# A change to a kernel

A Trainium2 kernel in Tile. Each change is traced through the code before it is run; then its result is given, and at the end why.

## The inputs

From the reference program:

~~~python
D_MODEL = 1024
BATCH = 1
SEQ = 512
DEPTH = 2
CTX_LEN = 256
GRID_W = 64
D_FF = 2816
N_MOD = 9
EPS = 1e-6
ROPE_BASE = 10000.0
Q_BLOCK = 128
MLA_HEADS = 8
MLA_NOPE = 64
MLA_ROPE = 32
MLA_V = 64
MLA_Q_LORA = 384
MLA_KV_LORA = 256
CONV_CH = 512
CONV_WIDTH = 31
HEAD_DIM = 64
GQA_HEADS = 8
GQA_KV_HEADS = 2
NA_HEADS = 8
WIN_H = 8
WIN_W = 16
EVEN_KV_COLS = MLA_KV_LORA + MLA_ROPE
EVEN_CONV_OFF = EVEN_KV_COLS + MLA_Q_LORA
EVEN_COLS = EVEN_CONV_OFF + 2 * CONV_CH
GQA_KV_W = GQA_KV_HEADS * HEAD_DIM
GQA_Q_W = GQA_HEADS * HEAD_DIM
NA_W = NA_HEADS * HEAD_DIM
ODD_KV_COLS = 2 * GQA_KV_W + 2 * NA_W
ODD_COLS = ODD_KV_COLS + GQA_Q_W + NA_W
MIX_OUT = MLA_HEADS * MLA_V + CONV_CH
kernel_name = "hybrid_conv_mla_gqa_natten_dit_block"
_drawn_inputs = setup_inputs
def setup_inputs(seed: int = 0) -> dict:
    key = jax.random.key(seed)
    k_x, k_c, k_ctx, k_cc, k_layers = jax.random.split(key, 5)
    inputs = {
        "x": jax.random.normal(k_x, (BATCH, SEQ, D_MODEL), jnp.float32),
        "c": jax.random.normal(k_c, (BATCH, D_MODEL), jnp.float32),
        "ctx": jax.random.normal(k_ctx, (BATCH, CTX_LEN, D_MODEL), jnp.float32),
        "c_ctx": jax.random.normal(k_cc, (D_MODEL,), jnp.float32),
    }
    layer_keys = jax.random.split(k_layers, DEPTH)
    for i in range(DEPTH):
        inputs.update(_layer_params(layer_keys[i], i))
    return inputs
def setup_inputs(seed=0):
    import zlib
    import numpy as np
    out = dict(_drawn_inputs(seed))
    spreads = {}
    factors = {'ctx': 3.265,
     'l0_mod_b': 3.49,
     'l0_ffn1_norm': 8.0,
     'l0_mix_norm': 8.0,
     'l0_mla_q_norm': 8.0,
     'l0_mla_w_uq': 3.418,
     'l0_mla_kv_norm': 8.0,
     'l0_mla_q_gain': 8.0,
     'l0_mla_k_gain': 8.0,
     'l0_conv_glu_b': 29.136,
     'l0_conv_dw_b': 30.141,
     'l0_conv_ln_g': 41.557,
     'l0_conv_ln_b': 38.529,
     'l0_ffn2_norm': 8.0,
     'l1_mod_b': 4.047,
     'l1_ffn1_norm': 8.0,
     'l1_mix_norm': 8.0,
     'l1_gqa_q_gain': 26.163,
     'l1_gqa_k_gain': 8.0,
     'l1_na_q_gain': 8.0,
     'l1_na_k_gain': 8.0,
     'l1_na_rpb': 57.869,
     'l1_ffn2_norm': 31.92}
    for name, (base, spread) in spreads.items():
        noise = np.random.default_rng([zlib.crc32(name.encode()), seed]).standard_normal(out[name].shape)
        drawn = base * np.exp(spread * noise) if base else spread * noise
        out[name] = __import__('jax').numpy.asarray(drawn.astype(out[name].dtype))
    for name, factor in factors.items():
        out[name] = (out[name] * factor).astype(out[name].dtype)
    return out
~~~

## The kernel

This version passes the check below. Parts that the changes do not touch are left out, as marked.

~~~python
from contextlib import ExitStack
import numpy as np
import concourse.bass as bass
import concourse.tile as tile
from concourse import mybir
F32 = mybir.dt.float32
F32R = mybir.dt.float32r
I32 = mybir.dt.int32
AF = mybir.ActivationFunctionType
ALU = mybir.AluOpType
AX = mybir.AxisListType
D = 1024
DFF = 2816
NF = DFF // 128
NL = 512
NC = 256
NT = NL + NC
EPS = 1e-6
CHUNKS = (8, 7, 7)
AREA = 1544
AREA_A = 1536
AREA_D = 1626
AREA_E = 1566
YW = NL + NC + 45
CW = NL + NC + 15
C1 = NL + 15
MLA_SCALE = 96.0 ** -0.5
HD_SCALE = 64.0 ** -0.5
NEG = -1.0e30
# ... lines 30 to 39 stand in the diff
QN_E = lambda nc: nc.vector
PRE = ()
PRE1 = ()
NKE = lambda nc: nc.vector
OORD = (0, 1, 4, 2, 5, 3, 6, 7)
OSP1 = ((6, 4), (6, 7), (7, 2))
GS = 0
GT = 5
QTV = True
ROPE_E = lambda nc, i: nc.vector
LR, LT, LV = 2, 4, 7
ORD = "SLTXRHMUVB"
HD = 0
FIRST = 98
NLATE = 2
D0 = 4
RBD = 4
RBW = 1
EVQ = ((1, 3), (1, 2, 3, 4, 5), (1, 3))
NS0 = (0, 0, 1, 1)
EVB = (1, 1)
NQA = ()
BA = 1
SPLIT = (1, 1, 2, 4)
QUART = (3, 4, 6, 7)
QUART6 = (2, 4, 5, 6)
_COLS = {}
def _cols():
    if _COLS:
        return _COLS
    off = 0
    for name, n in (
        ("modb0", 72), ("nrm0", 24), ("selv", 2), ("modb1", 72), ("nrm1", 24), ("sel", 8),
        ("kvg", 2), ("qg", 3), ("gq96", 1), ("gk96", 1), ("glub", 8), ("dw", 124), ("dwb", 4),
        ("lng", 4), ("lnb", 4), ("gkr", 32), ("gqr", 32),
        ("gqq", 64), ("gqk", 64),
        ("ident", 128),
    ):
        _COLS[name] = (off, n)
        off += n
    _COLS["_n"] = (off, 0)
    return _COLS
class Kern:
    def __init__(self, tc, es, ins, out, dbg=None):
# ... lines 84 to 101 left out
        self.st = pool("st", 8)
# ... lines 103 to 107 left out
        cols = _cols()
        self.sT = self.cbt()[:, 0:256].rearrange("p (k n) -> p k n", n=32)
        nc.sync.dma_start(self.sT, ins["cT"])
        nc.scalar.activation(self.sT, self.sT, AF.Silu)
        self.small = const.tile([128, cols["_n"][0]], F32, name="small")
        self.small0 = const.tile([128, FIRST], F32, name="small0")
        nc.scalar.dma_start(self.small0, ins["small"][:, :FIRST])
        self.sl = pool("sl", 1)
        self.rb = const.tile([128, NT], F32, name="rb")
        self.acc = const.tile([128, NT], F32, name="acc")
# ... lines 118 to 127 left out
        self.nagq = const.tile([128, 64], F32, name="nagq")
        self.evflip = 0
    def col(self, name):
        o, n = _cols()[name]
        return self.small0[:, o:o + n] if o < FIRST else self.small[:, o:o + n]
# ... lines 133 to 138 left out
    def rows(self, tags, w, n=8, per=2):
        if isinstance(tags, str):
            tags = [tags + str(i) for i in range(4)]
        ts = [self.area(t) for t in tags[:(n + per - 1) // per]]
        return [ts[i // per][:, (i % per) * w:(i % per + 1) * w] for i in range(n)]
    def t768(self):
        return self.tmp.tile([128, CW + 1], F32, name=self.nm("t"), tag="t")[:, :NT]
    def cbt(self):
        return self.cbp.tile([128, 2048], F32, name=self.nm("cb"), tag="cb")
    def mt(self):
        return self.mr.tile([128, 1024], F32, name=self.nm("m"), tag="m")
    def stat(self, n):
        if n <= 8:
            return self.sts.tile([128, 8], F32, name=self.nm("sm"), tag="sm")[:, :n]
        return self.st.tile([128, 48], F32, name=self.nm("st"), tag="st")[:, :n]
# ... lines 154 to 162 left out
    def mm(self, out, l, r, st, sp):
        self.nc.tensor.matmul(out, l.bitcast(F32R), r.bitcast(F32R), start=st, stop=sp)
    def mmf(self, out, l, r, st, sp):
        self.nc.tensor.matmul(out, l, r, start=st, stop=sp)
# ... lines 167 to 174 left out
    def unit(self, src, n, pin=lambda i: i, r=None):
        r = self.raw(src, n) if r is None else r
        hi = self.ws.tile([128, 1024], F32R, name=self.nm("wh"), tag="wh")[:, :n]
        lo = self.ws.tile([128, 1024], F32R, name=self.nm("wl"), tag="wl")[:, :n]
        pin(self.nc.scalar.copy(hi, r))
        pin(self.nc.vector.tensor_tensor(lo, r, hi.bitcast(F32), op=ALU.subtract))
        return hi, lo
# ... lines 182 to 189 left out
    def split(self, hi, lo, src, he="act"):
        hr = hi.bitcast(F32R)
        if he == "act":
            self.nc.scalar.copy(hr, src)
        elif he == "pool":
            self.pcopy(hr, src)
        else:
            self.nc.vector.tensor_copy(hr, src)
        self.tt(lo.bitcast(F32R), src, hi, ALU.subtract)
    def rstd(self, ss, n, inv_n, mul=None, pin=lambda i: i, bits=False):
# ... lines 200 to 206 left out
        for sl, iv in inv_n:
            pin(nc.vector.tensor_scalar(sl(v), sl(ss), iv, EPS, op0=ALU.mult, op1=ALU.add))
        if bits:
            pin(nc.vector.tensor_scalar(s.bitcast(I32), v.bitcast(I32), 1, None, op0=ALU.logical_shift_right))
            pin(nc.vector.tensor_scalar(r.bitcast(I32), s.bitcast(I32), -1.0, float(0x5f3759df), op0=ALU.mult, op1=ALU.add))
# ... lines 212 to 214 left out
        for _ in range(3 if bits else 1):
            pin(nc.vector.scalar_tensor_tensor(t, r, -0.5, v, op0=ALU.mult, op1=ALU.mult))
            pin(nc.vector.tensor_tensor(t, t, r, op=ALU.mult))
            pin(nc.vector.scalar_tensor_tensor(r, t, 1.5, r, op0=ALU.add, op1=ALU.mult))
# ... lines 219 to 221 left out
    def rb_from_acc(self, inv_n, nt, t0=0):
        for f in self.rb_steps(inv_n, nt, lambda i: i, self.t768, t0):
            f()
    def rb_steps(self, inv_n, nt, pin, buf, t0=0):
# ... lines 226 to 234 left out
        def f1():
            r = self.rstd(c["ps"][:, :k], k, inv_n, None, pin, True)
            c["dg"] = buf()[:, :nt]
            pin(nc.vector.tensor_tensor(c["dg"].rearrange("p (t n) -> p t n", n=128), self.col("ident").unsqueeze(1).broadcast_to((128, k, 128)),
# ... lines 239 to 244 left out
        st = [f0, f1]
        for a in range(0, nt, 512):
            b = min(nt, a + 512)
            st += [lambda a=a, b=b: f2(a, b), lambda a=a, b=b: f3(a, b)]
        return st
    def mod_unit(self):
        nc = self.nc
        L, m = self.mq[0]
# ... lines 253 to 265 left out
        self.msb = self.t768()
        nc.vector.tensor_copy(self.msb[:, :256], self.mps[:, 0:256])
    def mod_end(self):
        L = m = 0
        msb = self.msb
        p2 = self.p1()
        for b in range(2):
            self.mmf(p2[:, b * 8:b * 8 + 8], msb[:, b * 128:(b + 1) * 128], self.col("sel"), True, True)
        o = self.mod[L][:, m * 8:(m + 1) * 8, :].rearrange("p (c b) v -> p b c v", c=4)
        mb = self.col(f"modb{L}")[:, m * 8:(m + 1) * 8].rearrange("p (c b) -> p b c", c=4)
        self.tt(o, p2[:, :16].rearrange("p (b c v) -> p b c v", b=2, c=4),
                mb.unsqueeze(3).broadcast_to((128, 2, 4, 2)), ALU.add)
    def mod_col(self, f, u):
        nc = self.nc
        pin = self.pin
# ... lines 281 to 284 left out
        m = self.t768()[:, 0:128]
        self.mcol = {**getattr(self, "mcol", {}), f: m}
        pin(nc.vector.tensor_copy(m, p[:, 0:128]))
    def mod_sel(self, f):
        nc = self.nc
        pin = self.pin
        m = self.mcol.pop(f)
        q = self.p1()[:, 0:2]
        pin(nc.tensor.matmul(q, m, self.col("selv"), start=True, stop=True))
        pin(nc.vector.tensor_scalar(self.am[:, f, :], q, self.b1[:, f:f + 1], self.col("nrm0")[:, f:f + 1], op0=ALU.add, op1=ALU.mult))
    def mod_dve(self):
        nc = self.nc
        if self.cb is None:
            self.cb = self.cbt()
            nc.sync.dma_start(self.cb, self.I["cB"])
            nc.scalar.activation(self.cb, self.cb, AF.Silu)
        L, m = self.mq[0]
        nv = self.mv(L, m)
        f = m * 8 + self.mk
        u = self.mt()
        nc.sync.dma_start(u, self.I[f"modt{L}"][f - 16 * (L == 0)])
        for v in range(nv):
            o = u
            if v < nv - 1:
                o = self.tmp.tile([128, CW + 1], F32, name=self.nm("t"), tag="t")[:, :512].bitcast(mybir.dt.bfloat16)
# ... lines 310 to 312 left out
        if self.mk == 8:
# ... lines 314 to 316 left out
            self.tt(o, o, self.col(f"modb{L}")[:, m * 8:(m + 1) * 8].unsqueeze(2).broadcast_to((128, 8, nv)), ALU.add)
# ... lines 318 to 323 left out
        while (L, m) in self.mq:
            self.mod_dve()
    def set_am(self, L, j, m):
        g = self.col(f"nrm{L}")[:, j * 8:(j + 1) * 8].unsqueeze(2).broadcast_to((128, 8, 2))
        nv = self.mv(L, m)
        self.stt(self.am[:, :, :nv], self.mod[L][:, m * 8:(m + 1) * 8, :nv], 1.0, g[:, :, :nv], ALU.add, ALU.mult)
    def segs(self, lat_only):
        return ((0, NL, 0),) if lat_only else ((0, NL, 0), (NL, NT, 1))
    def sq_acc(self, d, b, a=0, pin=lambda i: i):
# ... lines 333 to 336 left out
        else:
            t = self.t768()[:, :b - a]
            pin(self.nc.scalar.activation(t, x, AF.Square))
            self.tt(acc, acc, t, ALU.add, self.nc.gpsimd)
    def prep(self, d, lat_only, pin=None):
        for a, b, v in self.segs(lat_only):
            s = self.am[:, d, v:v + 1]
            if pin:
                hi, x = self.xh[d][:, a:b], self.xv[d][:, a:b]
                pin(self.nc.scalar.activation(hi.bitcast(F32R), x, AF.Copy, scale=s))
                pin(self.nc.vector.scalar_tensor_tensor(self.xl[d][:, a:b].bitcast(F32R), x, s, hi, op0=ALU.mult, op1=ALU.subtract))
                continue
            self.pcopy(self.xh[d][:, a:b].bitcast(F32R), self.xv[d][:, a:b], s)
            self.stt(self.xl[d][:, a:b].bitcast(F32R), self.xv[d][:, a:b], s, self.xh[d][:, a:b], ALU.mult, ALU.subtract)
    def prep_rows(self, lat_only):
        W = 514 if lat_only else 770
        self.xh = self.rows("B", W)
        self.xl = self.rows("C", W)
    def prep_shift(self, L, m, lat_only):
        W = 514 if lat_only else 770
        sh = self.mod[L][:, m * 8:(m + 1) * 8, :]
        for d in range(8):
            sd = sh[:, d, 0:1].broadcast_to((128, 2)) if lat_only else sh[:, d, :]
            self.split(self.xh[d][:, W - 2:W], self.xl[d][:, W - 2:W], sd, "dve")
    def shift_cols(self, L, m):
        xs = self.xs4.rearrange("p (k s v) -> p k s v", k=8, s=2)
        self.split(xs[:, :, 0, :], xs[:, :, 1, :], self.mod[L][:, m * 8:(m + 1) * 8, :], "dve")
    def ffn(self, win, wout, lat_only, after, mid=None, late=None, fill=(), raws=(), split=None):
        nc = self.nc
        nt = NL if lat_only else NT
# ... lines 367 to 375 left out
        rb = self.rb_steps(1.0 / D, nt, lambda i: i, self.t768)
        rb = rb[:1] + [None] * RBW + rb[1:]
        off = 0
        d0 = 8 if split is None else D0
# ... lines 380 to 389 left out
        def product(u):
# ... lines 391 to 395 left out
            if u < n_late:
                kept.append((u, w))
# ... lines 398 to 407 left out
        def head():
# ... lines 409 to 412 left out
            for u in range(2):
                kept.append((u, ws[u]))
# ... lines 415 to 432 left out
        def gate_mul(j, pin=lambda i: i):
            r = []
            for u in (2 * j, 2 * j + 1):
                r.append(self.t768())
                pin(nc.vector.tensor_tensor(r2(r[-1]), v2(pt[u]), r2(self.rb), op=ALU.mult))
            return r
        def gate(j, h, l, su=None):
            pg, pu = pt[2 * j], pt[2 * j + 1]
            w2 = self.stat(4)
            for p, o in ((pg, 0), (pu, 2)):
                if 2 * j + o // 2 < n_late:
                    nc.vector.tensor_reduce(w2[:, o:o + 2], p[:, 768:772].rearrange("p (s v) -> p v s", s=2), axis=AX.X, op=ALU.add)
# ... lines 445 to 447 left out
            for a, b, v in self.segs(lat_only):
                nc.scalar.activation(sg[:, a:b], sg[:, a:b], AF.Silu, bias=w2[:, v:v + 1])
                self.stt(up[:, a:b], up[:, a:b], w2[:, 2 + v:3 + v], sg[:, a:b], ALU.add, ALU.mult)
            self.split(h, l, up[:, :nt])
        def back(d, hh, hl, n, og):
# ... lines 453 to 460 left out
            for a, b, o in og:
                v = int(a == NL)
                self.stt(self.xv[d][:, a:b], p[:, o:o + b - a], self.hg[:, d, v:v + 1], self.xv[d][:, a:b], ALU.mult, ALU.add)
        n_late = NLATE if late else 0
        u = j = 0
        if late:
            head()
            rb = [f for f in self.rb_steps(1.0 / D, nt, self.pin, self.t768)]
            tiny = lambda u, a, b: lambda: [shift_mm(u, k) for k in range(a, b)]
            hooks = {0: fill[4:6], 1: fill[6:] + rb[:1], 2: [self.mod_end, late[2], rb[1], late[3]], 4: [tiny(0, 0, 4)], 5: [tiny(0, 4, 8)] + rb[2:4],
                     6: [tiny(1, 0, 4)] + rb[4:], 7: [tiny(1, 4, 8), lambda: su.append(gate_mul(0, self.pin))]}
# ... lines 472 to 484 left out
        for ci, n in enumerate(CHUNKS):
            hh = self.rows(self.HA, nt, n)
            hl = self.rows("E", nt, n)
# ... lines 488 to 496 left out
            for d in range(8):
                if not (last and d > 5):
                    self.bg()
                if last and d >= d0:
                    back(d, hh, hl, n, og[:1])
                    split(d, 0)
# ... lines 503 to 506 left out
            if last and d0 < 8:
                for d in range(d0, 8):
                    back(d, hh, hl, n, og[1:])
                    split(d, 1)
# ... lines 511 to 514 left out
    def mix_rows(self):
        self.hh = self.rows("B", NT)
        self.hl = self.rows("C", NT)
    def mix_h(self, L, m, segs):
        for d in range(8):
            t = self.t768()
            hh, hl = self.hh[d], self.hl[d]
            for a, b, v in segs:
                self.stt(t[:, a:b], self.xv[d][:, a:b], self.am[:, d, v:v + 1], self.rb[:, a:b], ALU.mult, ALU.mult)
            for a, b, v in segs:
                sh = self.mod[L][:, m * 8 + d, v:v + 1]
                self.nc.scalar.activation(hh[:, a:b].bitcast(F32R), t[:, a:b], AF.Identity, bias=sh)
                self.stt(hl[:, a:b].bitcast(F32R), t[:, a:b], sh, hh[:, a:b], ALU.add, ALU.subtract)
    def sweep(self, src, off, N, kper, tiles, first=None, mid=None):
# ... lines 529 to 540 left out
        for k in range(0, 8, kper):
            kn = min(kper, 8 - k)
            kept.append((k, kn, self.unit(src[:, off + k * N:off + (k + kn) * N], kn * N)))
# ... lines 544 to 550 left out
    def up_tile(self, ps, hi, lo, t, ws, c0, N):
        n = len(ws)
        ts = slice(t * 128, (t + 1) * 128)
        for k in range(n):
            wh, wl = ws[k]
            for j, (h, w) in enumerate(((hi, wh), (lo, wh), (hi, wl))):
                self.mm(ps[:, :N], h[k][:, ts], w[:, c0:c0 + N], k == 0 and j == 0, k == n - 1 and j == 2)
    def pin(self, ins):
        self.tc.keep_in_program_order(ins)
    def flow(self, items, wo, pre):
        nc = self.nc
        pin = self.pin
        st = {}
        later = []
        bias = {}
        put = []
        N = len(items)
        for i in range(N + LV):
            for o in ORD:
                if o == "B" and i + BA < N or o == "S" and i == 0:
                    for b in range(0 if o == "S" else i + BA, i + BA + (o == "B")):
                        if b not in bias:
                            bias[b] = items[b][4]() if len(items[b]) > 4 else None
# ... lines 574 to 576 left out
                elif o == "T" and LT <= i < N + LT:
                    P, _, m = st[i - LT]
                    pt = self.pdb()
                    for k in range(m // 128):
                        ks = slice(k * 128, (k + 1) * 128)
                        pin(nc.tensor.transpose(pt[:, ks], P[:, ks], self.col("ident")))
                    PT = self.t768()
                    pin(nc.scalar.copy(PT[:, :m], pt[:, :m]))
                    st[i - LT] = PT
                elif o == "R" and LR <= i < N + LR:
                    P, sm, m = st[i - LR]
# ... lines 588 to 590 left out
                elif o == "M" and i < N:
                    if bias[i] is not None:
                        pin(nc.vector.tensor_tensor(ps[:, 0:256], ps[:, 0:256], bias.pop(i), op=ALU.add))
                    nm = self.stat(1)
                    pin(nc.vector.tensor_reduce(nm, ps[:, :n], axis=AX.X, op=ALU.max, negate=True))
                    P = self.t768()
                    sm = self.stat(1)
                    pin(nc.scalar.activation(P[:, :n], ps[:, :n], AF.Exp, bias=nm, accum_out=sm))
                    st[i] = (P, sm, n)
                elif o == "V" and i >= LV:
                    put.append(items[i - LV][2](st.pop(i - LV)))
# ... lines 602 to 610 left out
                elif o == "U" and i in pre:
                    self.pre.append(self.unit(wo[len(self.pre)], 1024, pin))
# ... lines 613 to 617 left out
    def pair_values(self, PT, second, col, v0, v1):
        self.PTs.append(PT)
# ... lines 620 to 624 left out
        for kt in range(n):
            for i, v in enumerate((v0[kt], v1[kt])):
                self.pin(self.nc.tensor.matmul(self.po[i * 64:(i + 1) * 64, col:col + 128], v,
# ... lines 628 to 642 left out
    def rope_tables(self, gname, cname, n, h):
        T = self.t768()[:, :4 * n * h].rearrange("p (i t j) -> p i t j", i=4, t=n)
        g = self.col(gname)
        tb = self.t768()[:, :2 * n * h]
# ... lines 647 to 653 left out
    def conv_unit(self, c):
        nc = self.nc
        pp = []
        for gu in range(2):
            wh, wl = self.unit(self.I["wconv"][c * 2 + gu], 1024)
            p = self.pd()
            pp.append(p)
            for k in range(8):
                ks = slice(k * 128, (k + 1) * 128)
                for i, (w, x) in enumerate(((wh, self.hh), (wh, self.hl), (wl, self.hh))):
                    for a, b in ((0, 512), (512, 768)):
                        self.mm(p[:, a:b], w[:, ks], x[k][:, a:b], k == 0 and i == 0, k == 7 and i == 2)
        sg = self.t768()
        gb = self.col("glub")
        nc.scalar.activation(sg, pp[1][:, :768], AF.Sigmoid, bias=gb[:, 4 + c:5 + c])
        yl = self.yb[c][:, 15:527].rearrange("p (r w) -> p w r", r=8)
        self.stt(yl, pp[0][:, 0:512].rearrange("p (w r) -> p w r", r=8), gb[:, c:c + 1],
                 sg[:, 0:512].rearrange("p (w r) -> p w r", r=8), ALU.add, ALU.mult)
        self.stt(self.yb[c][:, 15 + C1:15 + C1 + NC], pp[0][:, 512:768], gb[:, c:c + 1], sg[:, 512:768], ALU.add, ALU.mult)
    def conv_fan(self, c, Y):
        nc = self.nc
        y = self.yb[c]
        n = CW + 28
        for s in range(4):
            for g in range(4):
                m = min(n, YW - s)
                e = (nc.sync, nc.scalar)[(s + g) % 2]
                e.dma_start(Y[g][32 * s:32 * s + 32, 0:m], y[32 * g:32 * g + 32, s:s + m])
    def conv_mm(self, c, Y):
        nc = self.nc
        wd = self.mt()
        nc.sync.dma_start(wd, self.I["wdw"][PEC.index(c)])
        p = self.pd()
        for j in range(8):
            for a, b, o in LNREG:
                for g in range(4):
                    nc.tensor.matmul(p[32 * g:32 * g + 32, a:b], wd[:, j * 128 + 32 * g:j * 128 + 32 * g + 32],
                                     Y[g][:, o + 4 * j:o + 4 * j + b - a], start=j == 0, stop=j == 7, tile_position=(0, 32 * g))
        for a, b, o in LNREG:
            nc.scalar.activation(self.cv[c][:, o:o + b - a], p[:, a:b], AF.Identity, bias=self.col("dwb")[:, c:c + 1])
    def conv_taps(self, c, lo, hi, pin=lambda i: i):
        nc = self.nc
        y = self.yb[c]
        cv = self.cv[c]
        dw = self.col("dw")[:, c * 31:(c + 1) * 31]
        for w in range(lo, hi):
            yw = y[:, w:w + CW]
            if w == 0:
                pin(nc.scalar.activation(cv, yw, AF.Identity, bias=self.col("dwb")[:, c:c + 1], scale=dw[:, 0:1]))
            else:
                pin(nc.vector.scalar_tensor_tensor(cv, yw, dw[:, w:w + 1], cv, op0=ALU.mult, op1=ALU.add))
    def conv_ln(self):
        nc = self.nc
        pin = self.pin
        cv = self.cv
        def centre(c):
            for a, b, o in LNREG:
                y = cv[c][:, o:o + b - a]
                pin(nc.vector.tensor_tensor(y, y, self.rb[:, a:b], op=ALU.add))
        def sq(c):
            t = self.acc if c == 0 else self.mt()
            for a, b, o in LNREG:
                pin(nc.scalar.activation(t[:, a:b], cv[c][:, o:o + b - a], AF.Square))
            if c:
                pin(nc.gpsimd.tensor_tensor(self.acc, self.acc, t[:, :NT], op=ALU.add))
        def scale(c):
            for a, b, o in LNREG:
                y = cv[c][:, o:o + b - a]
                pin(nc.vector.tensor_tensor(y, y, self.rb[:, a:b], op=ALU.mult))
        rb = self.rb_steps(1.0 / 512, NT, pin, self.mt)
        mm = lambda i: (rb[i](), rb[i + 1])[1]
        st = [lambda c=c: (lambda: centre(c)) for c in range(4)]
        st += [lambda c=c: sq(c) for c in range(4)]
        st += [lambda: mm(0), lambda: mm(2), lambda: mm(4)]
        st += [lambda c=c: scale(c) for c in range(4)]
# ... lines 729 to 752 stand in the diff
        self.cv = self.rows(["D2", "D3"], CW, 4)
        E0, E1, E2 = (self.area(n) for n in ("E0", "E1", "E2"))
        natB = [E0[:, 384 * t:384 * (t + 1)] for t in range(4)] + [E1[:, 384 * t:384 * (t + 1)] for t in range(2)]
        natA = [E1[:, 768 + 256 * t:1024 + 256 * t] for t in range(3)] + [E2[:, 256 * t:256 * (t + 1)] for t in range(3)]
        kr = E2[:, 768:960].rearrange("p (t n) -> p t n", t=6)
        Y = [self.area(n)[:, :CW + 28] for n in ("A0", "A1", "A2", "A3")]
        for a in Y:
            nc.gpsimd.memset(a[96:128, CW + 27:CW + 28], 0.0)
        for c in range(4):
            for a, b in ((0, 15), (527, 542), (YW - 15, YW)):
                nc.vector.memset(self.yb[c][:, a:b], 0.0)
        self.tt(self.gcomb[:, :], self.col("gq96"), self.col("gk96"), ALU.mult)
        pt = self.sweep(self.I["wA"], 0, 288, 3, range(6), 4)
        sA = self.stat(12)
        for t in range(6):
            nc.vector.tensor_copy(natA[t], pt[t][:, 0:256])
            nc.vector.tensor_copy(kr[:, t, :], pt[t][:, 256:288])
            junk = self.t768()
            nc.scalar.activation(junk[:, :256], pt[t][:, 0:256], AF.Square, accum_out=sA[:, 2 * t:2 * t + 1])
            nc.scalar.activation(junk[:, 256:288], pt[t][:, 256:288], AF.Square, accum_out=sA[:, 2 * t + 1:2 * t + 2])
        v2 = lambda a, i: a.rearrange("p (t i) -> p t i", i=2)[:, :, i]
        rA = self.rstd(sA, 12, [(lambda a: v2(a, 0), 1.0 / 256), (lambda a: v2(a, 1), 1.0 / 32)])
        for t in range(6):
            self.pcopy(natA[t], natA[t], rA[:, 2 * t:2 * t + 1])
        self.conv_unit(0)
        self.conv_unit(1)
        self.conv_fan(1, Y)
        self.conv_unit(2)
        self.conv_unit(3)
        self.conv_mm(1, Y)
# ... lines 783 to 785 left out
        for t in range(6):
            (nc.scalar.copy if EVB[0] else nc.vector.tensor_copy)(natB[t], pt[t])
            junk = self.t768()
            nc.scalar.activation(junk[:, :384], pt[t], AF.Square, accum_out=sB[:, t:t + 1])
        rB = self.rstd(sB, 6, 1.0 / 384)
        for t in range(6):
            nc.scalar.activation(natB[t], natB[t], AF.Copy, scale=rB[:, t:t + 1])
# ... lines 793 to 797 left out
        for k, (hi, lo) in enumerate(((X[:, 0:1024], X[:, 1024:2048]), (E3[:, 0:1024], self.mt()))):
            r = self.raw(self.I["wukv"][k], 1024)
            self.split(hi, lo, r)
            wk.append((hi, lo))
        cq6 = self.rows("B", NT, 6)
        ck4 = self.rows(["B3", "C3"], NT, 4)
        ckh, ckl = ck4[:2], ck4[2:]
        cqh, cql = cq6[:3], cq6[3:]
        def lora_t(nat, hi, lo, n, gn):
            for k in range(n):
                p = self.pd()
                for t in range(6):
                    nc.tensor.transpose(p[:, t * 128:(t + 1) * 128], nat[t][:, k * 128:(k + 1) * 128], self.col("ident"))
                g = self.col(gn)[:, k:k + 1]
                nc.scalar.activation(hi[k].bitcast(F32R), p[:, :768], AF.Copy, scale=g)
                self.stt(lo[k].bitcast(F32R), p[:, :768], g, hi[k], ALU.mult, ALU.subtract)
# ... lines 814 to 817 left out
        K = [hv(a[:, i * 768:(i + 1) * 768]) for a in Ka for i in range(2)]
        h8 = lambda a: a.rearrange("p (h e) -> p h e", h=8)
        self.tt(kr, kr, v2(rA, 1).unsqueeze(2).broadcast_to((128, 6, 32)), ALU.mult)
        gk = self.col("gkr")
        self.tt(kr[:, 4:6, :], kr[:, 4:6, :], gk.unsqueeze(1).broadcast_to((128, 2, 32)), ALU.mult)
        T = self.rope_tables("gkr", "ropem", 4, 16)
        tm = [self.t768()[:, 0:64].rearrange("p (t j) -> p t j", t=4) for _ in range(4)]
# ... lines 825 to 827 left out
        self.tt(x1, tm[0], tm[1], ALU.subtract)
        self.tt(x2, tm[2], tm[3], ALU.add)
        for t in range(6):
            self.evac(K[t][:, :, 64:96], kr[:, t, :].unsqueeze(1).broadcast_to((128, 8, 32)))
        Qa = [self.area(n)[:, 0:1536] for n in ("E0", "E1", "C2")]
        Q = [hv(a[:, i * 768:(i + 1) * 768]) for a in Qa for i in range(2)]
        ws = [self.unit(self.I["wuq"][k], 768) for k in range(3)]
        T = self.rope_tables("gqr", "ropem", 4, 16)
        gq = self.col("gqr")
        for u in range(3):
# ... lines 838 to 840 left out
            for i in range(2):
# ... lines 842 to 847 left out
                sq = self.t768()
                nc.scalar.activation(sq, p[:, 0:768], AF.Square)
                nc.vector.tensor_reduce(sQ[:, i * 8:i * 8 + 8], h8(sq[:, 0:512]), axis=AX.X, op=ALU.add)
                nc.vector.tensor_reduce(sQ[:, 16 + i * 8:24 + i * 8], h8(sq[:, 512:768]), axis=AX.X, op=ALU.add)
# ... lines 852 to 858 left out
            tm = [self.t768()[:, 0:512].rearrange("p (t h s j) -> p t h s j", t=2, h=8, s=2) for _ in range(2)]
# ... lines 860 to 863 left out
            self.tt(qr[:, :, :, 0:16], tm[0][:, :, :, 0, :], tm[0][:, :, :, 1, :], ALU.subtract)
            self.tt(qr[:, :, :, 16:32], tm[1][:, :, :, 0, :], tm[1][:, :, :, 1, :], ALU.add)
            self.tt(qn, qn, rv(rQ[:, 0:16], 64), ALU.mult, nc.gpsimd if QNP[u] else None)
        V = self.rows("C", 512, 6, 3)
        Kp = [a.rearrange("p (t h e) -> p t h e", t=2, e=96) for a in Ka]
        for t in range(6):
# ... lines 870 to 875 left out
            sq = self.t768()
# ... lines 877 to 879 left out
            nc.vector.tensor_reduce(sK[:, i * 8:i * 8 + 8], h8(sq[:, 0:512]), axis=AX.X, op=ALU.add)
            if i:
                rK = self.rstd(sK, 16, 1.0 / 64)
                kn = Kp[t // 2][:, :, :, 0:64]
                self.tt(kn, kn, rK.rearrange("p (t h) -> p t h", t=2).unsqueeze(3).broadcast_to((128, 2, 8, 64)), ALU.mult, QN_E(nc))
        for c in (0, 2):
            self.conv_taps(c, 0, 31)
        bufs = [self.rows(t, NT, 4) for t in (["B0", "B1"], ["B3", "C3"], ["E2", "E3"])]
        def quarter(h, j, pin=self.pin):
            kth, ktl, qth, qtl = (b[0:96, :] for b in bufs[h % 3])
            p = (self.p1() if pin == self.pin else self.pd())[0:96, 0:384]
            nat, hi, lo = (K, kth, ktl) if j < 2 else (Q, qth, qtl)
            t0 = (j % 2) * 3
            cs = slice(t0 * 128, t0 * 128 + 384)
            hi, lo = hi[:, cs], lo[:, cs]
            for t in range(3):
                pin(nc.tensor.transpose(p[:, t * 128:(t + 1) * 128], nat[t0 + t][:, h, :], self.col("ident")))
            g = self.gcomb[0:96, :] if j < 2 else self.ones[0:96, 0:1]
            if HI_ACT:
                pin(nc.scalar.activation(hi.bitcast(F32R), p, AF.Copy, scale=g))
            else:
                pin(nc.vector.tensor_scalar(hi.bitcast(F32R), p, g, None, op0=ALU.mult))
            f = lambda: pin(nc.vector.scalar_tensor_tensor(lo.bitcast(F32R), p, g, hi, op0=ALU.mult, op1=ALU.subtract))
            if pin == self.pin and LO_LATER:
                return f
            f()
        mu = self.pd()
        for a, b, o in LNREG:
            for c in range(4):
                nc.tensor.matmul(mu[:, a:b], self.ones, self.cv[c][:, o:o + b - a], start=c == 0, stop=c == 3)
        nc.scalar.activation(self.rb, mu[:, 0:NT], AF.Copy, scale=-1.0 / 512)
# ... lines 911 to 916 stand in the diff
            if j > 1:
                if 0 not in orow:
                    orow[0] = self.rows(["E2", "E3"], NT, 4)
                hi, lo = orow[0][j - 2], orow[0][j]
            else:
                hi, lo = self.rows([("D0", "D1")[j]], NT, 2)
            pin(nc.scalar.copy(hi.bitcast(F32R), O[j]))
            pin(nc.vector.tensor_tensor(lo.bitcast(F32R), O[j], hi, op=ALU.subtract))
            return hi, lo
        orow = {}
        def mk(h, t):
            gs, n = (((0, 512, 0), (512, 768, 512)), 768) if t < 4 else (((512, 768, 0),), 256)
            kt0, nk = (0, 6) if t < 4 else (4, 2)
            def S():
                kth, ktl, qth, qtl = (b[0:96, :] for b in bufs[h % 3])
                ts = slice(t * 128, (t + 1) * 128)
                s = self.pda()
                for j, (q, k) in enumerate(((qth, kth), (qtl, kth), (qth, ktl))):
                    for a, b, o in gs:
                        self.pin(nc.tensor.matmul(s[:, o:o + b - a], q[:, ts].bitcast(F32R), k[:, a:b].bitcast(F32R),
                                                  start=j == 0, stop=j == 2))
                return s
            def V_(PT):
                vs = [V[kt0 + kt][:, h * 64:(h + 1) * 64] for kt in range(nk)]
                self.pair_values(PT, t % 2, (t // 2) * 128, vs, vs)
                if t == 5:
                    return self.put_heads(O[h // 2], h, 0, 384, True)
            ex = []
            if Q3 and h == 0 and t == 0:
                ex.append(lambda: quarter(0, 3))
            if 1 <= t <= 4 and h < 7:
# ... lines 948 to 959 stand in the diff
        e = (self.nc.vector, self.nc.gpsimd, self.nc.vector, self.nc.gpsimd)
        for i, y in enumerate((x1, x2, x1, x2)):
            self.tt(tm[i], y, T[i].unsqueeze(1).broadcast_to((128, nh, 32)), ALU.mult, e[i])
        self.tt(x1, tm[0], tm[1], ALU.subtract)
        self.tt(x2, tm[2], tm[3], ALU.add, self.nc.gpsimd)
    def head_stats(self, src, dst, sq, nh):
        self.nc.scalar.activation(sq[:, :nh * 64], src, AF.Square)
        self.nc.vector.tensor_reduce(dst, sq[:, :nh * 64].rearrange("p (h e) -> p h e", h=nh), axis=AX.X, op=ALU.add)
    def odd_mixer(self):
        nc = self.nc
        A0, A1, D2, D3, E2, E3 = (self.area(n) for n in ("A0", "A1", "D2", "D3", "E2", "E3"))
        h8 = lambda a: a.rearrange("p (h e) -> p h e", h=8)
        cq = [h8(A0[:, 512 * t:512 * (t + 1)]) for t in range(3)] + [h8(A1[:, 0:512])]
        ck = A1[:, 512:1280].rearrange("p (t h e) -> p t h e", t=6, h=2)
        nkr = [self.area(n)[:, 0:1536] for n in ("A2", "A3")]
        nk = [h8(a[:, 512 * t:512 * (t + 1)]) for a in nkr for t in range(3)]
        nqr = [D2[:, 0:1536], D3[:, 0:512]]
        nv = self.rows(["D0", "D1"], 512, 6, 3)
        nq = [h8(D2[:, 512 * t:512 * (t + 1)]) for t in range(3)] + [h8(D3[:, 0:512])]
        cv = D3[:, 512:1280].rearrange("p (t n) -> p t n", t=6)
        bias = self.rows(["E0", "E1"], 384, 8, 4)
        v64 = E2[:, 0:1536].rearrange("p (t n) -> p t n", t=3)
        X = self.cbt()
        self.cb = None
        tms = [X[:, i * 256:(i + 1) * 256] for i in range(3)]
        cnt = []
        mask = E3[:, 0:1024].rearrange("p (b y) -> p b y", b=4)
        nc.scalar.dma_start(mask, self.I["mask"].rearrange("p (b y) -> p b y", b=4))
        for h in range(8):
            nc.scalar.dma_start(bias[h], self.I["rpbT"][:, h * 384:(h + 1) * 384])
        W = self.I["wodd"]
# ... lines 991 to 993 left out
        for t in range(4):
            (nc.scalar.copy if t in EVQ[0] else nc.vector.tensor_copy)(cq[t], hv(pt[t], 8))
            self.head_stats(pt[t], sq_[:, t * 8:(t + 1) * 8], self.t768(), 8)
        pt = self.sweep(W, 4096, 256, 4, range(6))
        sk_ = self.stat(12)
        for t in range(6):
            nc.vector.tensor_copy(ck[:, t], hv(pt[t][:, 0:128], 2))
            nc.scalar.copy(cv[:, t], pt[t][:, 128:256])
            self.head_stats(pt[t][:, 0:128], sk_[:, t * 2:(t + 1) * 2], self.t768(), 2)
# ... lines 1003 to 1008 left out
        self.tt(ck[:, 4:6], ck[:, 4:6], self.col("gqk").unsqueeze(1).unsqueeze(1).broadcast_to((128, 2, 2, 64)), ALU.mult)
# ... lines 1010 to 1013 left out
        tb = self.t768()[:, :128]
        nc.sync.dma_start(tb, self.I["nag"])
        self.tt(self.nagq, tb[:, 0:64], tb[:, 64:128], ALU.mult)
        pt = self.sweep(W, 6144, 512, 2, range(6))
        snk = self.stat(48)
        for t in range(6):
            (nc.scalar.copy if t in EVQ[1] else nc.vector.tensor_copy)(nk[t], hv(pt[t], 8))
            self.head_stats(pt[t], snk[:, t * 8:(t + 1) * 8], self.t768(), 8)
        rnk = self.rstd(snk, 48, 1.0 / 64)
        for t in range(6):
            self.tt(nk[t], nk[t], rnk[:, t * 8:(t + 1) * 8].unsqueeze(2).broadcast_to((128, 8, 64)), ALU.mult, NKE(nc))
            self.tt(nk[t], nk[t], self.nagq.unsqueeze(1).broadcast_to((128, 8, 64)), ALU.mult, NKE(nc))
        pt = self.sweep(W, 14336, 512, 2, range(4))
        snq = self.stat(32)
        for t in range(4):
            (nc.scalar.copy if t in EVQ[2] else nc.vector.tensor_copy)(nq[t], hv(pt[t], 8))
            self.head_stats(pt[t], snq[:, t * 8:(t + 1) * 8], self.t768(), 8)
# ... lines 1031 to 1035 left out
        for g in range(2):
            kd.append([self.t768() for _ in range(2)])
# ... lines 1038 to 1040 left out
            self.tt(kdv[1].bitcast(F32R), src, kdv[0], ALU.subtract)
        gk = {}
        def gq_split(h, pin):
# ... lines 1044 to 1053 left out
            def f():
                for ts, x in xs:
                    pin(nc.vector.tensor_tensor(pv[:, ts, 1, :], x, pv[:, ts, 0, :].bitcast(F32), op=ALU.subtract))
# ... lines 1057 to 1065 left out
        def gqa_T():
            kk4 = self.rows(["B0", "B1"], NT, 4)
# ... lines 1068 to 1086 left out
        B2, C1, C2 = (self.area(n) for n in ("B2", "C1", "C2"))
        Og = [B2[:, 512 * j:512 * (j + 1)] for j in range(3)] + [C2[:, 0:512]]
        On = [C1[:, 512 * j:512 * (j + 1)] for j in range(3)] + [C2[:, 512:1024]]
# ... lines 1090 to 1095 left out
        def na_split(h, j):
# ... lines 1097 to 1100 left out
            if j < 2:
                kv = kp[:, j * 384:(j + 1) * 384].rearrange("p (t s e) -> p t s e", t=3, s=2)
                x = nkr[j][:, :, hs]
                hi, lo = kv[:, :, 0, :], kv[:, :, 1, :]
            else:
# ... lines 1106 to 1109 left out
                hi, lo = qv[:, 0, ts], qv[:, 1, ts]
                x = x.unsqueeze(2).broadcast_to((128, x.shape[1], 2, 64))
            self.pin(nc.gpsimd.tensor_scalar(hi.bitcast(F32R), x, 1.0, 1.0, op0=ALU.mult, op1=ALU.mult))
            return lambda: self.pin(nc.vector.tensor_tensor(lo.bitcast(F32R), x, hi, op=ALU.subtract))
# ... lines 1114 to 1122 left out
        def mkg(h, t):
# ... lines 1124 to 1131 left out
            def V_(PT):
                vs = [cv[:, kt, g * 64:(g + 1) * 64] for kt in range(6)]
                self.pair_values(PT, t % 2, (t // 2) * 128, vs, vs)
# ... lines 1135 to 1138 left out
        def mkn(h, b):
# ... lines 1140 to 1152 left out
            def B():
                tm = tms[len(cnt) % 3]
                cnt.append(0)
                self.pin(nc.gpsimd.tensor_tensor(tm, bias[h][:, y0:y0 + 256], mask[:, b, :], op=ALU.add))
# ... lines 1157 to 1164 left out
        def osplit(j, pin=plain):
            if j not in done:
                n = OORD.index(j)
                a_ = "A0 A1 A2 A3 E0 E1".split()[n // 3 * 2:n // 3 * 2 + 2]
                if n % 3 == 0:
                    orow[n // 3] = self.rows(a_, 512, 6, 3)
                hi, lo = orow[n // 3][n % 3], orow[n // 3][3 + n % 3]
                o = Og[j] if j < 4 else On[j - 4]
                pin(nc.scalar.copy(hi.bitcast(F32R), o))
                f = lambda: pin(nc.vector.tensor_tensor(lo.bitcast(F32R), o, hi, op=ALU.subtract))
                done[j] = (hi, lo)
# ... lines 1176 to 1179 left out
        def add(it, ex):
            items.append((it[0], it[1], it[2], ex) + tuple(it[3:]))
        L = lambda f, *a: (lambda: f(*a))
        for t in range(4):
            add(mkg(0, t), [L(na_split, 0, j) for j in range(4) if NS0[j] == t] + [L(na_quarter, 0, j) for j in range(4) if j + 1 == t])
        for h in range(8):
# ... lines 1186 to 1189 left out
            for i, q in enumerate(seq):
# ... lines 1191 to 1193 left out
                ex = []
                if h == 0 and i == 0:
                    ex.append(L(na_quarter, 0, 3))
                if h < 7:
                    ex += [L(na_split, h + 1, j) for j in range(4) if SPLIT[j] == i]
                    ex += [L(na_quarter, h + 1, j) for j in range(4) if (QUART if h < 6 else QUART6)[j] == i]
                if h < 6:
                    if i == GS:
                        ex.append(L(gq_split, h + 2, P_))
                    if i == GT:
                        ex.append(L(gq_T, h + 2, P_))
                if (h, i) in OSP1:
                    ex.append(L(osplit, OORD[OSP1.index((h, i))], P_))
                add(it[int(q[1])], ex)
# ... lines 1208 to 1212 left out
    def mix_out(self, wo, ops, L, lat_only, after):
        nc = self.nc
        nt = NL if lat_only else NT
        for d in range(8):
            nc.scalar.dma_start(self.xv[d][:, :nt], self.I["xs"][:, d, :nt])
        for d in range(8):
            wh, wl = self.pre.pop(0) if self.pre else self.unit(wo[d], 1024)
            p = self.pd()
            for n, k in enumerate(KORD):
                ks = slice(k * 128, (k + 1) * 128)
                oh, ol = ops[k]
                for i, (w, h) in enumerate(((wh, oh), (wh, ol), (wl, oh))):
                    for a, b, v in self.segs(lat_only):
                        self.mm(p[:, a:b], w[:, ks], h[:, a:b], n == 0 and i == 0, n == 7 and i == 2)
            for a, b, v in self.segs(lat_only):
                self.stt(self.xv[d][:, a:b], p[:, a:b], self.mod[L][:, 40 + d, v:v + 1], self.xv[d][:, a:b], ALU.mult, ALU.add)
# ... lines 1229 to 1233 left out
    def build(self):
# ... lines 1235 to 1239 left out
        self.xv = self.rows("A", NT)
        raws, cols = [], []
        for d in range(8):
            cols.append(self.area(f"D{d - 2}")[:, 0:1024] if 2 <= d < 6 else self.mt())
            nc.sync.dma_start(cols[d], I["modp"][d])
            nc.sync.dma_start(self.xv[d], I["xT"][:, d, :])
            if d == 0:
                raws += [self.raw(I["win0a"][u], 1024) for u in range(2)]
        nc.scalar.dma_start(self.small[:, FIRST:], I["small"][:, FIRST:])
        self.b1 = self.stat(8)
        nc.vector.tensor_scalar(self.b1, self.col("modb0")[:, 8:16], 1.0, None, op0=ALU.add)
        nc.vector.tensor_copy(self.identr, self.col("ident"))
        self.prep_rows(False)
        def first0(step, d):
            if d > 7:
                return
            if step == 0:
                self.mod_col(d, cols[d])
            else:
                self.mod_sel(d)
                self.prep(d, False, self.pin)
        for L in range(2):
            last = L == 1
            nt = NL if last else NT
            def gate(m):
                self.need(L, m)
                self.set_hg(L, m, 0.5)
            def spill(d, segs=self.segs(False)):
                for a, b, v in segs:
                    self.sq_acc(d, b, a)
                    if not (last and v):
                        nc.gpsimd.dma_start(I["xs"][:, d, a:b], self.xv[d][:, a:b])
            segs = self.segs(False)
            def halves(d, v):
                spill(d, segs[v:v + 1])
# ... lines 1275 to 1282 stand in the diff
                self.need(L, 4)
                self.need(L, 3)
                self.set_am(L, 1, 4)
            first = dict(late=(first0, lambda d: self.sq_acc(d, NT, 0, self.pin), lambda: self.shift_cols(0, 0), lambda: self.prep_shift(0, 0, False)), raws=raws, fill=[self.mod_unit] * 8) if L == 0 else {}
            self.ffn(I[f"win{L}a"], I[f"wout{L}a"], False, spill, {0: lambda: gate(2), 2: ready}, split=halves, **first)
            self.dump(f"f1_{L}")
            ops = self.odd_mixer() if last else self.even_mixer()
            self.xv = self.rows("D" if last else "A", nt)
            self.need(L, 7)
            self.set_am(L, 2, 7)
            self.need(L, 6)
            self.prep_rows(last)
            self.prep_shift(L, 6, last)
            def after_mix(d):
                self.prep(d, last)
                self.sq_acc(d, nt)
            self.mix_out(I[f"wo{L}"], ops, L, last, after_mix)
            self.dump(f"mx_{L}")
            def mid2():
                if not last:
                    self.need(1, 1)
                    self.set_am(1, 0, 1)
                    self.need(1, 0)
                    self.prep_rows(False)
                    self.prep_shift(1, 0, False)
            def after2(d):
                if last:
                    nc.scalar.dma_start(self.out[:, d, :], self.xv[d])
                else:
                    self.prep(d, False)
                    self.sq_acc(d, NT)
# ... lines 1314 to 1322 left out
def _wout(w):
    w = w.reshape(NF, 128, 8, 128)
    o, f0 = [], 0
    for n in CHUNKS:
        for d in range(8):
            o.append(w[f0:f0 + n, :, d].transpose(1, 0, 2).reshape(-1))
# ... lines 1329 to 1336 left out
def _rope(dim):
    t = np.arange(NL)
# ... lines 1339 to 1341 left out
    col = (t % 64).astype(np.float32)
    ang = np.concatenate([row[:, None] * inv, col[:, None] * inv], axis=-1).astype(np.float32)
    lay = lambda a: np.ascontiguousarray(_perm(a).reshape(4, 128, -1).transpose(1, 0, 2).reshape(128, -1).astype(np.float32))
    return lay(np.cos(ang)), lay(np.sin(ang))
def _perm(a):
    return a.reshape(8, 64, -1).transpose(1, 0, 2).reshape(NL, -1)
# ... lines 1348 to 1356 left out
def _mask():
    m = np.full((128, 4, 32, 8), NEG, np.float32)
    st = (0, 8, 24, 32)
    for b in range(4):
        for c in range(16):
            col = 16 * b + c
            s = min(max(col - 8, 0), 48) - st[b]
            m[c * 8:(c + 1) * 8, b, s:s + 16, :] = 0.0
    return m.reshape(128, -1)
def layout(a):
# ... lines 1367 to 1369 left out
    r["xT"] = np.ascontiguousarray(tok.T.reshape(8, 128, NT).transpose(1, 0, 2))
# ... lines 1371 to 1378 left out
    cols = _cols()
    small = np.zeros((128, cols["_n"][0]), np.float32)
    def put(name, v):
        o, n = cols[name]
        small[:v.shape[0] if v.ndim == 2 else 128, o:o + n] = v
    rep = lambda v: np.broadcast_to(v, (128, v.shape[0]))
    for L in range(2):
# ... lines 1386 to 1416 left out
    put("lng", _pp(a["l0_conv_ln_g"]))
    put("lnb", _pp(a["l0_conv_ln_b"]))
# ... lines 1419 to 1426 left out
    r["small"] = small
# ... lines 1428 to 1447 left out
def build(nc, arrays, dbg=()):
# ... lines 1449 to 1451 left out
    out = nc.dram_tensor("out_0", (128, 8, NL), F32, kind="ExternalOutput").ap()
    ins["xs"] = nc.dram_tensor("xs", (128, 8, NT), F32).ap()
    dg = {n: nc.dram_tensor("dbg_" + n, (128, 8, NT), F32, kind="ExternalOutput").ap() for n in dbg}
# ... lines 1455 to 1457 left out
def kernel(**inputs):
# ... lines 1459 to 1465 left out
    o = o.transpose(2, 1, 0).reshape(64, 8, D).transpose(1, 0, 2).reshape(1, NL, D)
    return np.ascontiguousarray(o)
~~~

## The check

Each version is built for the chip and then run in the instruction-level simulator with its race detector on. The run must end, and the outputs must be finite and agree with the reference within bounds. A version can fail by a data race, a semaphore race, a deadlock, NaN or inf, wrong values, a read of memory that it has not written, or a refusal by the build. The simulator fills memory that was never written with NaN and refuses most reads of bytes that still belong to an earlier tile. Tile gives a tile its slot at its first write; tiles of one tag take their slots in the order in which the code first writes them, while other ready work may be reordered; a deadlock over slots is found when the kernel is built. The race detector takes semaphore waits and drains, with what follows from them, as order. Queue order serves between TensorE's matmuls and transposes, except in the row-tile case below; on another engine it does not order a compute instruction's write after an earlier compute instruction's read, whatever the distance. It also counts as data races, when nothing orders them, two engines on one PSUM bank and 32-partition quadrant, reads included; two matmuls from different row tiles of one tiling mode into one bank and quadrant; and two Pool instructions in which different Q7 cores both read or both write the same 16 partitions, the cores being counted from each operand's start partition. A wait on an engine's compute instruction covers its earlier compute instructions. Most reads of SBUF or PSUM bytes last written under another tensor's name are refused, padding included.

## Change 1, to the kernel above

~~~diff
--- before.py
+++ after.py
@@ -30,10 +30,10 @@
 LNREG = ((0, 512, 0), (512, 768, C1))
 PEC = (1, 3)
 LNS = (5, 6, 7, 8, 9, 11, 13, 15, 23, 29, 30, 31, 32, 33, 34)
+CAS = (35, 36, 41, 42, 43, 44, 47)
 HI_ACT = True
 LO_LATER = True
-CONVHI = "pool"
-KORD = (0, 1, 2, 5, 3, 4, 7, 6)
+KORD = (0, 1, 4, 5, 2, 6, 7, 3)
 OSP = (24, 36, 46)
 QNP = (0, 0, 0)
 Q3 = 0
@@ -729,24 +729,32 @@
         return st
     def conv_act(self):
         nc = self.nc
-        ops = []
-        for c0, th, tl in ((0, "E0", "E1"), (2, "D2", "D3")):
-            ss = []
-            for c in (c0, c0 + 1):
-                z = self.cv[c]
-                s = self.t768()
-                g = self.col("lng")[:, c:c + 1]
-                bb = self.col("lnb")[:, c:c + 1]
-                nc.scalar.activation(s[:, 0:512].rearrange("p (w r) -> p r w", r=8),
-                                     z[:, 0:512].rearrange("p (r w) -> p r w", r=8), AF.Silu, bias=bb, scale=g)
-                nc.scalar.activation(s[:, 512:768], z[:, C1:C1 + 256], AF.Silu, bias=bb, scale=g)
-                ss.append(s)
-            hi = self.rows([th], NT, 2)
-            lo = self.rows([tl], NT, 2)
-            for i in range(2):
-                self.split(hi[i], lo[i], ss[i], CONVHI)
-                ops.append((hi[i], lo[i]))
-        return ops
+        pin = self.pin
+        hf = self.nagq[:, 0:8]
+        o = _cols()["lng"][0]
+        nc.vector.tensor_scalar(hf, self.small[:, o:o + 8], 0.5, None, op0=ALU.mult)
+        th, hi, lo = {}, {}, {}
+        def half(c):
+            th[c] = self.mt()[:, :CW]
+            g, b = hf[:, c:c + 1], hf[:, 4 + c:5 + c]
+            pin(nc.scalar.activation(th[c], self.cv[c], AF.Tanh, bias=b, scale=g))
+            pin(nc.scalar.activation(self.cv[c], self.cv[c], AF.Identity, bias=b, scale=g))
+            return lambda: pin(nc.vector.scalar_tensor_tensor(th[c], th[c], 1.0, self.cv[c], op0=ALU.add, op1=ALU.mult))
+        def parts(c):
+            if c % 2 == 0:
+                a, b = (("E0", "E1"), ("D2", "D3"))[c // 2]
+                hi[c], hi[c + 1] = self.rows([a], NT, 2)
+                lo[c], lo[c + 1] = self.rows([b], NT, 2)
+            vs = ((lambda x: x[:, 0:512].rearrange("p (w r) -> p w r", r=8), th[c][:, 0:512].rearrange("p (r w) -> p w r", r=8)),
+                  (lambda x: x[:, 512:768], th[c][:, C1:C1 + 256]))
+            for f, x in vs:
+                pin(nc.gpsimd.tensor_scalar(f(hi[c]).bitcast(F32R), x, 1.0, 1.0, op0=ALU.mult, op1=ALU.mult))
+            def low():
+                for f, x in vs:
+                    pin(nc.vector.tensor_tensor(f(lo[c]).bitcast(F32R), x, f(hi[c]), op=ALU.subtract))
+            return low
+        st = [lambda c=c, f=f: f(c) for f, c in ((half, 0), (half, 1), (parts, 0), (parts, 1), (half, 2), (half, 3), (parts, 2), (parts, 3))]
+        return st, hi, lo
     def even_mixer(self):
         nc = self.nc
         self.yb = self.rows(["D0", "D1"], YW, 4)
@@ -911,6 +919,7 @@
         for j in (2, 3, 0, 1):
             quarter(0, j, lambda i: i)
         ln = self.conv_ln()
+        act, ch, cl = self.conv_act()
         O = self.rows(["B2", "A3"], NT, 4)
         done = {}
         def osplit(j, pin=lambda i: i):
@@ -948,12 +957,16 @@
                 ex.append(lambda: quarter(h + 1, t - 1))
             if h * 6 + t in OSP:
                 ex.append(lambda: done.update({OSP.index(h * 6 + t): osplit(OSP.index(h * 6 + t), self.pin)}))
+            if h * 6 + t in CAS:
+                ex.append(act[CAS.index(h * 6 + t)])
             if h * 6 + t in LNS:
                 ex.append(ln[LNS.index(h * 6 + t)])
             return S, n, V_, ex
         self.flow([mk(h, t) for h in range(8) for t in range(6)], self.I["wo0"], PRE)
         ops = [osplit(j) if j not in done else done[j] for j in range(4)]
-        return ops + self.conv_act()
+        for f in act[len(CAS):]:
+            f()()
+        return ops + [(ch[c], cl[c]) for c in range(4)]
     def rope_q(self, x, T, nh):
         tm = [self.t768()[:, 0:nh * 32].rearrange("p (h j) -> p h j", h=nh) for _ in range(4)]
         x1, x2 = x[:, :, 0:32], x[:, :, 32:64]
@@ -1275,8 +1288,8 @@
                 if v and d == RBD:
                     self.rb_from_acc(1.0 / D, NL)
                     self.mix_rows()
+                    self.mix_h(L, 3, segs[:1])
                 if v and d == 7:
-                    self.mix_h(L, 3, segs[:1])
                     self.rb_from_acc(1.0 / D, NT, NL)
                     self.mix_h(L, 3, segs[1:])
             def ready():
~~~

### Trace

1. The diff, hunk by hunk.
- Constants: `CAS` added (seven item indices); `CONVHI` removed; `KORD` reordered.
- `conv_act`: Silu becomes Tanh and Identity on ScalarE, plus a VectorE `scalar_tensor_tensor`. It writes `nagq[:, 0:8]`, takes `th[c]` from `mt()` (tag "m"), overwrites `cv[c]` in place, and puts `hi` in E0/D2 and `lo` in E1/D3. GpSimd makes hi, VectorE makes lo. It returns eight deferred steps.
- `even_mixer`: `conv_act()` is called before `flow`; steps 0 to 6 run as extras of items in `CAS`; step 7 runs after `flow`.
- `halves`: `mix_h(L, 3, segs[:1])` moves from d == 7 to d == RBD = 4.

2. Arithmetic. With u = g·z + b, silu(u) = (u/2)(1 + tanh(u/2)). `hf` holds 0.5 × the eight columns from "lng"; `_cols` places ("lng", 4) directly before ("lnb", 4), so `hf[:, c]` is g/2 and `hf[:, 4 + c]` is b/2. `th` = tanh(u/2), `cv` = u/2, and `(th + 1.0) * cv` gives silu(u). The offset of "lng" is above FIRST = 98, so `self.small` is the right tile, and `small[:, FIRST:]` is loaded in `build`. The Trainium skill, "ScalarE: Activation LUTs", lists tanh in the set that holds exp, with a 4 ULP budget, so precision is no concern.

3. `nagq`. Its first 8 columns are written by `tensor_scalar(hf, ...)` before any read. In `odd_mixer`, `self.tt(self.nagq, tb[:, 0:64], tb[:, 64:128], ALU.mult)` rewrites all 64 columns of the same tile before the `nk` multiply. Tile tracks that write after the ScalarE reads of `hf`.

4. Are all CW = 783 columns of `cv[c]` written? The old code read 0:512 and C1:C1+256 = 527:783. `half` reads all of `self.cv[c]`, so columns 512:527 are new reads.
- c = 0, 2: `conv_taps` at w == 0 does `activation(cv, yw, ...)` over the full 783 columns. Its source `yb` has the three memsets (0:15, 527:542, 798:813) and `conv_unit` fills 15:527 and 542:798. All written.
- c = 1, 3 (PEC): `conv_mm` writes `self.cv[c][:, o:o + b - a]` for LNREG = (0, 512, 0) and (512, 768, 527), that is 0:512 and 527:783. `centre`, `sq` and `scale` use the same LNREG ranges. No printed line writes 512:527.
- `self.cv = self.rows(["D2", "D3"], CW, 4)` puts cv[1] at D2 columns 783:1566, so the gap is D2 columns 1295:1310, 60 bytes per partition; cv[3] has the same gap in D3.
- `rows` calls `self.area(t)` afresh, and the body of `area` is left out. Its use with tags, and re-requests such as `self.rows(["E2", "E3"], ...)` during `flow`, show a new tile per call. The gap bytes then were last written under an earlier D2 tile, or never.
- `pin(nc.scalar.activation(th[c], self.cv[c], AF.Tanh, bias=b, scale=g))` for c = 1 reads those 15 columns. That is a read of bytes the current tile has not written, at `act[1]`, item 36. Lines 783 to 785 and 793 to 797 are short left-out stretches concerning the second sweep and `wk`; the printed writers of `cv` leave the gap open.

5. Timing against the layer norm. `conv_ln` has 4 + 4 + 3 + 4 = 15 steps, matching the 15 entries of LNS; the four `scale` steps sit at items 31 to 34. `half(0)` at 35 and `half(1)` at 36 follow them. CAS maps: 35 half 0, 36 half 1, 41 parts 0, 42 parts 1, 43 half 2, 44 half 3, 47 parts 2, and parts 3 after `flow` through `f()()`. The deferral of returned closures lies in left-out lines of `flow`; `centre` and `quarter` use the same return form. With 48 items and `range(N + LV)`, item 47 has later trips for its closure.

6. Area slots for `parts`.
- `parts(0)` at item 41 takes E0 and E1, which hold Q[0..3] from `Qa`. The last `quarter` calls are for h + 1 = 7 at h = 6, t = 1 to 4, items 37 to 40. `quarter(7, 3)` at item 40 transposes Q[3..5]; those are the last reads, ahead of item 41 in code order.
- `parts(2)` at item 47 takes D2 and D3, which hold `cv`. The last `cv` read is the closure of `half(3)` from item 44. It precedes the first write of the new tiles, so the release can occur.
- Each area holds two rows of 768 = 1536 columns, within AREA_A and AREA_E.

7. Tag "m" slots. `th[0]` and `th[1]` live from items 35, 36 to 41, 42; `th[2]` and `th[3]` from 43, 44 to 47 and the end. At most two are live, plus a short overlap if `low` of parts 1 is deferred past item 43; its writes do not depend on `th[2]`, but ScalarE is pinned and would stall until VectorE reaches `low`. The `bufs` of pool `mr` and the last use of the `wk` lo tile are not printed, so the count cannot be formed.

8. Layout in `parts`. `th[:, 0:512]` as "p (r w) -> p w r" with r = 8 reads index r·64 + w; `hi[:, 0:512]` as "p (w r) -> p w r" writes w·8 + r. This is the old mapping. The context part reads 527:783 into 512:768, 256 columns each. All operands are SBUF, legal for GpSimd, and `na_split` has the same instruction form with a float32r output. Both Pool instructions start at partition 0 over 128 partitions, so each Q7 core keeps its own 16 partitions. The gap columns of `th` never reach `hi` or `lo`, so the fault of step 4 does not change values; it is the read itself that is refused.

9. `KORD` = (0, 1, 4, 5, 2, 6, 7, 3) holds each of 0 to 7 once; start and stop go by n. `CONVHI` had one printed use, which is removed.

10. The moved `mix_h`. In `ffn`, for d ≥ d0 = 4 the first pass does only `og[:1]` and `split(d, 0)`; the second loop runs `split(d, 1)` for d = 4 to 7. At v = 1, d = 4 the latent columns of all eight `xv[d]` are final and squared. `mix_h` follows `rb_from_acc(1.0 / D, NL)` and `mix_rows()` and touches only columns 0:512 of `rb`, `xv`, `hh`, `hl`. `am` and the shift come from `ready`, the hook at chunk 2, whose call site is left out; its key places it in the last chunk before these splits. The remaining `back` calls read HA and E rows, not B or C.

11. Weighing. Steps 2, 3, 5, 6, 8, 9 and 10 close. Step 7 leaves a possible slot deadlock that cannot be counted from the printed lines. Step 4 is certain on every schedule once the run reaches item 36 of layer 0: the Tanh over the full width of `cv[1]` reads columns 512:527, which `conv_mm` skips. The expected report is a read of bytes that belong to an earlier D2 tile; a NaN report from the same read is the lesser alternative.

Verdict before the run: it reads memory that it has not written, or goes out of bounds (chance of passing: 10 in 100).

### Result

The version read memory that it had not written, or went out of bounds.

~~~text
RuntimeError: Attempt to read data for sbuf tensor D2_632_4994 (id: 554) accessed memory that's potentially conflicting with
  - D2_407_3404 (line 138, 
~~~

## Trying a fix

Step 4 found this fault: D2_632_4994 is likely the `cv` tile in D2, read over old bytes of D2_407_3404 (the message is cut after line 138). Each operation of `half` has to keep to the LNREG ranges, which also mends cv[3] in D3.

~~~diff
--- before.py
+++ after.py
@@ -738,7 +738,12 @@
             th[c] = self.mt()[:, :CW]
             g, b = hf[:, c:c + 1], hf[:, 4 + c:5 + c]
-            pin(nc.scalar.activation(th[c], self.cv[c], AF.Tanh, bias=b, scale=g))
-            pin(nc.scalar.activation(self.cv[c], self.cv[c], AF.Identity, bias=b, scale=g))
-            return lambda: pin(nc.vector.scalar_tensor_tensor(th[c], th[c], 1.0, self.cv[c], op0=ALU.add, op1=ALU.mult))
+            vs = [(th[c][:, o:o + n - a], self.cv[c][:, o:o + n - a]) for a, n, o in LNREG]
+            for t, z in vs:
+                pin(nc.scalar.activation(t, z, AF.Tanh, bias=b, scale=g))
+                pin(nc.scalar.activation(z, z, AF.Identity, bias=b, scale=g))
+            def full():
+                for t, z in vs:
+                    pin(nc.vector.scalar_tensor_tensor(t, t, 1.0, z, op0=ALU.add, op1=ALU.mult))
+            return full
         def parts(c):
             if c % 2 == 0:
~~~

`conv_mm` writes 0:512 and 527:783 of `cv[1]` and `cv[3]`. The patched `half` reads and writes just those ranges, and `parts` reads the same ranges of `th`, so columns 512:527 are never touched. The tiles and the order of steps stay as they were. The simulator's message came after the build had succeeded, so the slot deadlock of step 7 is unlikely. A later fault in layer 0 or 1 that this one hid remains the main risk. Chance of passing: 88 in 100.

The patched version passed the check.

The run confirms the patch, which was not run on a chip. It cures the fault: no instruction reads the gap of cv[1] or cv[3]. "Each operation of `half` has to keep to the LNREG ranges" is too wide: `conv_taps` writes cv[0] and cv[2] in full. The price is six instructions for three; a split for `PEC` alone would do. That D2_632_4994 is the `cv` tile was a guess; the run bears it out, since the patch changes only `half`, which reads no other D2 tile.

## Why change 1 failed

Most reads of bytes that still belong to an earlier tile are refused, whether or not the values are used.

The kernel before the change has the same `conv_mm`; it was protected because its Silu read only `z[:, 0:512]` and `z[:, C1:C1 + 256]`.

The three instructions of `half` are elementwise, and the stale columns reach no result, so the code settles that only the checker objects.

The trace in hindsight. Step 4 decided it: gap 512:527 of cv[1], D2 columns 1295:1310, read at item 36, all of which recount. It inferred a fresh tile per `area` call from a left-out body; the two D2 names in the message bear that out, and they settle the NaN alternative of step 11 in favour of the earlier-tile report. Steps 5, 7 and 10 rested on left-out lines (closure deferral in `flow`, the `bufs` of `mr`, the call site of `ready` and the tags in `self.HA`). The patched version differs only inside `half` and takes the same tiles, so the possible "m" slot deadlock of step 7 does not occur, and steps 5 and 10 hold in the simulator.

To carry over. When a change replaces per-segment reads of a padded row with one full-width instruction, list the columns each producer path writes under the current tile, since one path (here `conv_mm`) may skip the padding that another fills.
